# A change to a kernel

A Trainium2 kernel in raw Bass. Each change is traced through the code before it is run; then its result is given, and at the end why.

## The inputs

From the reference program:

~~~python
D_MODEL = 1024
BATCH = 1
SEQ = 512
DEPTH = 2
CTX_LEN = 256
GRID_W = 64
MIX_WIDTH = D_MODEL
GLA_HEADS = 4
GLA_DV = MIX_WIDTH // 2 // GLA_HEADS
GLA_DK = GLA_DV // 2
GLA_RANK = 16
GLA_TAU = 16.0
GLA_CHUNK = 64
GLA_K_W = GLA_HEADS * GLA_DK
GLA_V_W = GLA_HEADS * GLA_DV
FOURIER_GROUPS = 4
FOURIER_WIDTH = MIX_WIDTH // 4
CONV_GROUPS = 4
CONV_WIDTH = MIX_WIDTH - GLA_V_W - FOURIER_WIDTH
CONV_K = 3
FFN_HIDDEN = -(-8 * D_MODEL // (3 * 256)) * 256
RMS_EPS = 1e-6
N_MOD = 6
STATE_COLS = GLA_K_W + GLA_V_W + 2 * GLA_RANK
IN_COLS = STATE_COLS + GLA_K_W + GLA_V_W + FOURIER_WIDTH + 3 * CONV_WIDTH
STATE_SPLITS = [GLA_K_W, GLA_K_W + GLA_V_W, GLA_K_W + GLA_V_W + GLA_RANK]
kernel_name = "hybrid_gla_fourier_conv_dit_block"
_drawn_inputs = setup_inputs
def setup_inputs(seed: int = 0) -> dict:
    key = jax.random.key(seed)
    ks = jax.random.split(key, 24)
    f32 = jnp.float32
    D = D_MODEL
    def nrm(k, shape, scale):
        return jax.random.normal(k, shape, f32) * scale
    def gain(k, shape):
        return 1.0 + 0.05 * jax.random.normal(k, shape, f32)
    return {
        "x": nrm(ks[0], (BATCH, SEQ, D), 1.0),
        "c": nrm(ks[1], (BATCH, D), 1.0),
        "ctx": nrm(ks[2], (BATCH, CTX_LEN, D), 1.0),
        "c_ctx": nrm(ks[3], (D,), 1.0),
        "w_mod": nrm(ks[4], (DEPTH, D, N_MOD * D), 0.5 * D ** -0.5),
        "b_mod": nrm(ks[5], (DEPTH, N_MOD * D), 0.02),
        "g_mix_pre": gain(ks[6], (DEPTH, D)),
        "g_mix_post": gain(ks[7], (DEPTH, D)),
        "g_ffn_pre": gain(ks[8], (DEPTH, D)),
        "g_ffn_post": gain(ks[9], (DEPTH, D)),
        "w_in": nrm(ks[10], (DEPTH, D, IN_COLS), D ** -0.5),
        "w_dec_f": nrm(ks[11], (DEPTH, GLA_RANK, GLA_K_W), GLA_RANK ** -0.5),
        "b_dec_f": nrm(ks[12], (DEPTH, GLA_K_W), 0.1),
        "w_dec_b": nrm(ks[13], (DEPTH, GLA_RANK, GLA_K_W), GLA_RANK ** -0.5),
        "b_dec_b": nrm(ks[14], (DEPTH, GLA_K_W), 0.1),
        "gla_norm_w": gain(ks[15], (DEPTH, GLA_V_W)),
        "conv_w": nrm(ks[16], (DEPTH, CONV_K, CONV_WIDTH), CONV_K ** -0.5),
        "conv_b": nrm(ks[17], (DEPTH, CONV_WIDTH), 0.02),
        "w_out": nrm(ks[18], (DEPTH, MIX_WIDTH, D), MIX_WIDTH ** -0.5),
        "w_ffn_in": nrm(ks[19], (DEPTH, D, 2 * FFN_HIDDEN), D ** -0.5),
        "w_ffn_out": nrm(ks[20], (DEPTH, FFN_HIDDEN, D), FFN_HIDDEN ** -0.5),
    }
def setup_inputs(seed=0):
    import zlib
    import numpy as np
    out = dict(_drawn_inputs(seed))
    spreads = {}
    factors = {'ctx': 2.79,
     'c_ctx': 4.06,
     'g_mix_post': 3.214,
     'g_ffn_post': 3.18,
     'b_dec_f': 4.914,
     'b_dec_b': 4.862,
     'gla_norm_w': 5.357,
     'conv_b': 8.0}
    for name, (base, spread) in spreads.items():
        noise = np.random.default_rng([zlib.crc32(name.encode()), seed]).standard_normal(out[name].shape)
        drawn = base * np.exp(spread * noise) if base else spread * noise
        out[name] = __import__('jax').numpy.asarray(drawn.astype(out[name].dtype))
    for name, factor in factors.items():
        out[name] = (out[name] * factor).astype(out[name].dtype)
    return out
~~~

## The kernel

This version passes the check below. Parts that the changes do not touch are left out, as marked.

~~~python
from contextlib import ExitStack
import numpy as np
import concourse.bass as bass
from concourse import mybir
from concourse.alu_op_type import AluOpType as ALU
F32 = mybir.dt.float32
F32R = mybir.dt.float32r
I32 = mybir.dt.int32
ACT = mybir.ActivationFunctionType
P = 128
DEPTH, D, SEQ, CTX = 2, 1024, 512, 256
TOK = SEQ + CTX
KT = D // P
TT_ALL, TT_LAT = TOK // P, SEQ // P
HEADS, DK, DV, RANK, CHUNK = 4, 64, 128, 16, 64
HID = 2816 // P
BLOCKS = (8, 8, 6)
EPS = 1e-6
LN_SET = "natural_log_exp_and_others"
KW, VW, FW = HEADS * DK, HEADS * DV, 256
C_LR = KW + VW
C_Q = C_LR + 2 * RANK
C_R = C_Q + KW
C_F = C_R + VW
C_B, C_C, C_U = C_F + FW, C_F + 2 * FW, C_F + 3 * FW
W_IN = ([("lr", 0, C_LR)] + [("k", j, j * P) for j in range(2)] + [("v", j, KW + j * P) for j in range(4)]
        + [("r", j, C_R + j * P) for j in range(4)] + [("q", j, C_Q + j * P) for j in range(2)]
        + [("f", j, C_F + j * P) for j in range(2)] + [("c", j, C_C + j * P) for j in range(2)]
        + [("u", j, C_U + j * P) for j in range(2)] + [("b", j, C_B + j * P) for j in range(2)])
STATE_NAMES = ("lr", "k", "v")
STEPS = [(0, 4), (1, 5), (0, 5), (1, 4), (0, 0), (1, 3), (0, 1), (1, 2), (0, 2), (1, 1), (0, 3), (1, 0)]
FILLS = ((5, 5, 5, 5, 5, 5), (5, 5, 4, 4))
PB, PG, PCW, PCB, PGN, PCOLS = 0, 48, 80, 86, 88, 92
def tiles_of(L):
    return (4, 5, 0, 1, 2, 3) if L == 0 else (0, 1, 2, 3)
def fill_of(L, tt):
    sizes = FILLS[0] + FILLS[1]
    at = len(FILLS[0]) * L + tiles_of(L).index(tt)
    return sum(sizes[:at]), sizes[at]
def build_order():
    order = [("start", 0, 0, 8), ("sums", 0, 0), ("start", 0, 8, 8), ("prenorm", 0, 0)]
    mod = [16]
    def mod_one(L):
        if L == 0 and mod[0] < 48:
            order.append(("mod", 0, mod[0]))
            mod[0] += 1
    for L in range(DEPTH):
        z, t, s, d = list(range(TT_ALL)), list(range(6)), list(range(12)), list(range(12))
        for x, (name, j, _) in enumerate(W_IN):
            order.append(("proj", L, x))
            mod_one(L)
            if 1 <= x <= 3:
                order.append(("z", L, z.pop(0)))
                order.append(("z", L, z.pop(0)))
            if 4 <= x <= 8:
                order.append(("turn", L, t.pop(0)))
            if x == 4:
                mod_one(L)
                order.append(("turn", L, t.pop(0)))
            if x >= 10:
                if s:
# ... lines 62 to 64 left out
        while d:
            if s:
                order.append(("suffix", L, s.pop(0)))
            mod_one(L)
            order.append(("dstate", L, d.pop(0)))
        tiles = tiles_of(L)
        for tt in tiles:
            order.append(("four", L, tt))
            mod_one(L)
        for g in (0, 1):
            order.append(("gate", L, tiles[0], g))
        for s4 in range(5 if L == 0 else 4):
            order.append(("dft", L, s4))
            mod_one(L)
        if L == 0:
            order.append(("modend", 0))
        for a, tt in enumerate(tiles):
# ... lines 82 to 103 left out
ORDER = build_order()
def chunks_of(e):
    kind, L = e[0], e[1]
    if kind == "start":
        return [("mod", L, m) for m in range(e[2], e[2] + e[3])]
    if kind == "fill":
        m, n = fill_of(L, e[2])
        return [("mod", 1, i) for i in range(m, m + n)]
    if kind == "mod":
        return [("mod", L, e[2])]
    if kind == "proj":
        return [("in", L, W_IN[e[2]][2])]
    if kind == "dft":
        return [("dft", e[2])]
    if kind == "wout":
        return [("out", L, m) for m in range(KT)]
    if kind == "ffn_in":
        out = []
        for p in range(e[3], e[3] + BLOCKS[e[2]]):
            out += [("fin", L, p), ("fin", L, HID + p)]
        return out
    if kind == "ffn_out":
        first = sum(BLOCKS[:e[2]])
        return [("fout", L, m, first, BLOCKS[e[2]]) for m in range(KT)]
    return []
def tokens(L, name=None):
    return TOK if L == 0 or name in STATE_NAMES else SEQ
def segments(T):
    return [(0, SEQ, 0)] + ([(SEQ, TOK, 1)] if T > SEQ else [])
def norm_tokens(e):
    return TOK if e[1] == 0 or (e[0] != "postnorm" and e[2] == 0) else SEQ
class Plan:
    def __init__(self):
        self.n0, self.full, self.before, self.evac, self.acc = {}, {}, {}, {}, {}
        n, used, kinds, copies, acc = 0, dict.fromkeys(("A0", "A1", "N0", "N1", "G0", "G1"), 0), {}, {}, 0
        g = 0
        for e in ORDER:
            kind, L = e[0], e[1]
            self.n0[e] = n
            n += len(chunks_of(e))
            units = []
            if kind == "start" and e[2] == 0:
                units = ["G0"]
            elif kind == "proj":
                units = [f"A{acc % 2}"]
                self.acc[e] = acc % 2
# ... lines 150 to 186 left out
            for u in units:
                used[u] += 1
            fk = kind
            if kind in ("start", "mod", "modend", "fill", "coef", "proj", "dft", "sums", "prenorm", "wout", "ffn_in",
                        "ffn_out"):
                fk = None
            if fk:
# ... lines 194 to 197 left out
    def tile_turn(L, tt):
        return tiles_of(L).index(tt) % 2
PLAN = Plan()
N_MOD0 = 16
LOW_V = (0, 3, 5, 7)
RAW, RING = 2, 4
N_CHUNKS = PLAN.total
def bass_hybrid_block(nc: bass.Bass, stream, xT, pos_row, pos_col, cols, wdec, masks, mats, wide, x_keep, out):
    with ExitStack() as ctx:
        def sb(name, shape, dt=F32, stack=None):
            return (stack or ctx).enter_context(nc.sbuf_tensor(name, shape, dt))
        def sem(name):
            return ctx.enter_context(nc.semaphore(name))
# ... lines 211 to 222 left out
        ident = sb("ident", [P, P])
        eps = sb("eps", [P, 1])
        csil = sb("csil", [P, KT, 2])
        c4 = sb("c4", [P, KT, 4], F32R)
        modT = sb("modT", [P, 48, 2])
        coef = sb("coef", [P, DEPTH, 6, KT, 2])
        dec = sb("dec", [P, 12, 4])
        start, mix, ffn = ExitStack(), ExitStack(), ExitStack()
        with start:
            raw0 = sb("raw0", [P, N_MOD0, 1024], stack=start)
        with ffn:
            y = sb("y", [P, KT, TOK], stack=ffn)
            hidden, norm = ExitStack(), ExitStack()
            with hidden:
# ... lines 237 to 246 left out
        with mix:
# ... lines 248 to 252 left out
            S = sb("S", [P, 2, 12, 2, DV], stack=mix)
            r_s = sb("r_s", [P, 4, TOK], stack=mix)
            early, late = ExitStack(), ExitStack()
            with early:
                lrT = sb("lrT", [33, TOK], stack=early)
                eu = sb("eu", [P, 2, KW], stack=early)
                vst = sb("vst", [P, 2, TOK], stack=early)
                zs = sb("zs", [P, 2, 2 * KW], stack=early)
                cgz = sb("cgz", [P, 2, TOK], stack=early)
# ... lines 262 to 264 left out
            with late:
                E = sb("E", [P, 2, 2, 3, 2, P], stack=late)
                Pm = sb("Pm", [P, 2, 2, 2, 2, P], stack=late)
                osq = sb("osq", [P, 4 * P], stack=late)
                rb = sb("rb", [P, 2, 4, P], stack=late)
        def ps(name, n):
            return ctx.enter_context(nc.psum_tensor(name, [P, n], F32))
        A = [ps("A0", 1024), ps("A1", 1024)]
        N = ps("N", 1024)
        G = [ps("G0", 512), ps("G1", 512)]
        first_in = [sem(f"first_in{j}") for j in range(N_MOD0)]
        raw_in = [sem(f"raw_in{j}") for j in range(RAW)]
        hi_done, lo_done, chunk_used = sem("hi_done"), sem("lo_done"), sem("chunk_used")
        free = {u: sem(f"free_{u}") for u in ("A0", "A1", "N0", "N1", "G0", "G1")}
# ... lines 279 to 281 left out
        x_kept, x_back, out_sent = sem("x_kept"), sem("x_back"), sem("out_sent")
# ... lines 283 to 292 left out
            sem("ssq_ready"), sem("rstd_ready"), sem("xnew_ready"), sem("sq_ready"), sem("sq_used"))
        haff_ready, hhi_ready = sem("haff_ready"), sem("hhi_ready")
        hlo_ready_p, hlo_ready_v, yn_ready = sem("hlo_ready_p"), sem("hlo_ready_v"), sem("yn_ready")
        mod_read, coef_step = sem("mod_read"), sem("coef_step")
        ghi_ready, g_ready = sem("ghi_ready"), sem("g_ready")
        dve_step, act_step = sem("dve_step"), sem("act_step")
        def col(L, at, n=1):
            return par[:, L * PCOLS + at:L * PCOLS + at + n]
        def turn(L, tt):
            return tiles_of(L).index(tt) % 2
        def nth(L, tt):
            return 6 * L + tiles_of(L).index(tt)
        def lo_wait(eng, n):
            eng.wait_ge(lo_done, n - N_MOD0 + 1)
        def read_out(eng, e):
            for u, before in PLAN.before[e]:
                eng.wait_ge(free[u], before + 1)
        def proj(L, name, j):
            return ("proj", L, [w[:2] for w in W_IN].index((name, j)))
        def pre_no(L, which):
            return 2 * L + which
        def h_wait(eng, q, k):
            behind = sum(v < k for v in LOW_V)
            if k in LOW_V:
                eng.wait_ge(hlo_ready_v, len(LOW_V) * q + behind + 1)
            else:
                eng.wait_ge(hlo_ready_p, (KT - len(LOW_V)) * q + k - behind + 1)
        def unit_of(e):
            u = PLAN.before[e][0][0]
            return G[int(u[1])][:, :]
        def o_at(b, h):
            pr, hp = divmod(h, 2)
            return A[b][:, hp * 512 + pr * P:hp * 512 + (pr + 1) * P]
        def o_all(b, mean):
            return A[b][:, :].rearrange("p (q m r) -> p q m r", q=2, m=2)[:, :, mean, :]
        def y_all(h, tt):
            return h[:, 0:4, tt * P:(tt + 1) * P].rearrange("p (r q) t -> p q r t", q=2)
# ... lines 330 to 348 left out
            def low(n, i=None):
                at = n - N_MOD0 + 1
                pool.wait_ge(hi_done, at if i is None else 4 * i + at)
                pool.tensor_tensor(w_lo[:, n % RING, :], raw[:, n % RAW, :], w_hi[:, n % RING, :].bitcast(F32),
                                   ALU.subtract).then_inc(lo_done, 1)
            def low_until(end):
                n, rounds = done[0], (end - done[0]) // 4
                if rounds > 1:
                    with pool.Fori(0, rounds, 1) as i:
                        for j in range(4):
                            low(n + j, i)
                    n += 4 * rounds
                for m in range(n, end):
                    low(m)
                done[0] = end
# ... lines 364 to 380 left out
        def _(pe):
            def unit_free(e):
                for u, before in PLAN.before[e]:
                    if before:
                        pe.wait_ge(free[u], before)
            def split_matmul(dst, n, T, k, src, first, last):
                s, (hi, lo) = n % RING, src
                wh, wl = w_hi[:, s, k * P:(k + 1) * P], w_lo[:, s, k * P:(k + 1) * P]
                for a, b, p in ((wh, hi, 0), (wh, lo, 1), (wl, hi, 2)):
                    for t0, t1, _ in segments(T):
                        m = pe.matmul(dst[:, t0:t1], a, b[:, k, t0:t1], start=(first and p == 0), stop=(last and p == 2))
                return m
            def project(dst, n, T, src, K=KT, ready=None):
                for k in range(K):
                    if ready:
                        ready(k)
                    m = split_matmul(dst, n, T, k, src, k == 0, k == K - 1)
                m.then_inc(chunk_used, 1)
            def mod_matmul(dst, n):
                for k in range(KT):
                    for w in (w_hi, w_lo):
                        m = pe.matmul(dst, w[:, n % RING, k * P:(k + 1) * P], c4[:, k, :],
                                      start=(k == 0 and w is w_hi), stop=(k == KT - 1 and w is w_lo))
                m.then_inc(chunk_used, 1)
            H = (h_hi, h_lo)
            for e in ORDER:
                kind, L = e[0], e[1]
                n0 = PLAN.n0[e]
                if kind == "start":
                    pe.wait_ge(csil_ready, 1)
                    for m in range(e[2], e[2] + e[3]):
                        pe.wait_ge(first_in[m], 16)
                        for k in range(KT):
                            mm = pe.matmul(G[0][:, 2 * m:2 * m + 2], raw0[:, m, k * P:(k + 1) * P], csil[:, k, :],
                                           start=(k == 0), stop=(k == KT - 1))
                        mm.then_inc(chunk_used, 1)
                elif kind == "mod":
                    if e[2] == 16:
                        pe.wait_ge(c_ready, 1)
                    unit_free(e)
                    lo_wait(pe, n0)
                    mod_matmul(N[:, 4 * e[2]:4 * e[2] + 4], n0)
                elif kind == "fill":
                    b = turn(L, e[2])
                    unit_free(("o", L, e[2]))
                    for j in range(len(chunks_of(e))):
                        lo_wait(pe, n0 + j)
                        mod_matmul(A[b][:, 4 * j:4 * j + 4], n0 + j)
                elif kind == "proj":
                    name, j, _ = W_IN[e[2]]
                    unit_free(e)
                    lo_wait(pe, n0)
                    ready = (lambda k: h_wait(pe, pre_no(L, 0), k)) if e[2] == 0 else None
                    project(A[PLAN.acc[e]], n0, tokens(L, name), H, ready=ready)
                elif kind == "z":
# ... lines 436 to 440 left out
                    pe.matmul(unit_of(e), lrT[0:33, tt * P:(tt + 1) * P], wd[:, :],
                              start=True, stop=True).then_inc(full["z"], 1)
                elif kind == "turn":
                    unit_free(e)
# ... lines 445 to 447 left out
                    for tt in range(TT_ALL):
                        m = pe.transpose(G[tt // 4][:, (tt % 4) * P:(tt % 4 + 1) * P], src[:, tt * P:(tt + 1) * P], ident[:, :])
                    m.then_inc(full["turn"], 1)
                elif kind == "suffix":
                    g, tt = STEPS[e[2]]
# ... lines 453 to 483 left out
                elif kind == "dft":
# ... lines 485 to 494 left out
                    for ch in range(2):
                        dst = A[ch][:, SEQ:TOK] if ctx_part else A[ch][:, 0:SEQ]
                        for a, tt in enumerate(tts):
                            for part in range(2):
# ... lines 499 to 502 left out
                                for p, (l, r) in enumerate(((lhs[0], w_hi), (lhs[0], w_lo), (lhs[1], w_hi))):
                                    m = pe.matmul(dst, l, r[:, s, o:o + w], start=(first and p == 0), stop=(last and p == 2))
                    m.then_inc(chunk_used, 1)
                elif kind == "gate":
                    tt, g = e[2], e[3]
# ... lines 508 to 513 left out
                elif kind == "score":
                    tt = e[2]
                    b = turn(L, tt)
                    unit_free(e)
                    pe.wait_ge(qk_ready, 2 * (nth(L, tt) + 1))
                    for g in range(2):
                        for pr in range(2):
                            for hp in range(2):
                                row = slice(hp * 64, hp * 64 + 64)
                                o = hp * 512 + (g * 2 + pr) * P
                                m = pe.matmul(N[:, o:o + P], E[row, b, g, 1, pr, :], E[row, b, g, 0, pr, :], start=True, stop=True)
                    m.then_inc(full["score"], 1)
                elif kind == "o":
                    tt = e[2]
                    b = turn(L, tt)
                    unit_free(e)
                    pe.wait_ge(mod_read, nth(L, tt) + 1)
                    read_out(pe, ("score", L, tt))
                    read_out(pe, ("dstate", L, 11))
                    for h in range(HEADS):
# ... lines 534 to 543 left out
                elif kind == "msq":
                    b = turn(L, e[2])
                    pe.wait_ge(osq_ready, nth(L, e[2]) + 1)
                    for hp in range(2):
                        m = pe.matmul(A[b][:, hp * 512 + 256:hp * 512 + 512], one_v[:, :], osq[:, hp * 256:(hp + 1) * 256],
                                      start=True, stop=True)
                    m.then_inc(full["msq"], 1)
                elif kind == "wout":
                    T = tokens(L)
                    pe.wait_ge(ylo_ready, 6 * L + len(tiles_of(L)))
                    read_out(pe, ("dft", L, 0))
                    pe.wait_ge(conv_ready, 2 * (L + 1))
                    with pe.Fori(0, KT // 4, 1) as i:
                        for j in range(4):
                            pe.wait_ge(lo_done, 4 * i + (n0 + j - N_MOD0 + 1))
                            pe.wait_ge(free[f"A{j % 2}"], 2 * i + (PLAN.acc[e][j % 2] + j // 2))
                            project(A[j % 2], n0 + j, T, H)
                elif kind == "ffn_in":
                    T, nb = tokens(L), BLOCKS[e[2]]
                    tile = (lambda k: h_wait(pe, pre_no(L, 1), k)) if e[2] == 0 else None
                    with pe.Fori(0, nb // 2, 1) as i:
                        for j in range(4):
                            pe.wait_ge(lo_done, 4 * i + (n0 + j - N_MOD0 + 1))
                            pe.wait_ge(free[f"A{j % 2}"], 2 * i + (PLAN.acc[e][j % 2] + j // 2))
                            project(A[j % 2], n0 + j, T, H, ready=tile if j == 0 else None)
                elif kind == "ffn_out":
                    T = tokens(L)
                    last = 1 + HID * L + sum(BLOCKS[:e[2] + 1])
                    pe.wait_ge(g_ready, last - 1)
                    def ready(k):
                        if k == BLOCKS[e[2]] - 1:
                            pe.wait_ge(g_ready, last)
# ... lines 576 to 596 left out
        def _(act):
            steps = [0]
            def link(ins):
                steps[0] += 1
                ins.then_inc(act_step, 1)
                act.wait_ge(act_step, steps[0])
            def high(n, i=None, per=4):
                if n >= N_CHUNKS:
                    return
                r = 16 * ((n - N_MOD0) // RAW + 1)
                act.wait_ge(raw_in[n % RAW], r if i is None else (16 * per // RAW) * i + r)
                src = raw[:, n % RAW, :]
                if n >= N_MOD0 + RING:
                    act.wait_ge(chunk_used, n - RING + 1 if i is None else per * i + (n - RING + 1))
                act.activation(w_hi[:, n % RING, :], src, ACT.Copy).then_inc(hi_done, 1)
            def normalise(e, T, dst, parts, eps_col):
                for (a, b, u) in parts:
                    act.activation(dst[:, a:b], N[:, a:b], ACT.Ln, bias=eps_col).then_inc(free[u], 1)
                read_out(act, e)
                return act.activation(dst[:, 0:T], dst[:, 0:T], ACT.Exp, scale=-0.5)
# ... lines 617 to 621 left out
            for dst, src in ((mask, masks), (mat, mats), (chan, wide[:, 0:256]), (one_d, wide[:, 256:384]),
                             (one_v, wide[:, 384:512]), (ident, wide[:, 512:640])):
                act.dma_start(dst[:], src).then_inc(consts_in, 16)
            act.dma_start(wd[:, :], wdec[:, 0, :]).then_inc(wd_in, 16)
            act.wait_ge(par_in, 16)
            act.activation(csil[:, :, :], par[:, DEPTH * PCOLS:DEPTH * PCOLS + 16].rearrange("p (v k) -> p k v", v=2),
                           ACT.Silu).then_inc(csil_ready, 1)
            act.wait_ge(csil_ready, 1)
            act.activation(c4[:, :, 0:2], csil[:, :, :], ACT.Copy).then_inc(c4hi_ready, 1)
            act.preload_act_table_set(LN_SET)
            act.wait_ge(eps_set, 1)
            for e in ORDER:
                kind, L = e[0], e[1]
                n0, nc_ = PLAN.n0[e], len(chunks_of(e))
                if kind in ("mod", "fill"):
                    for j in range(nc_):
                        high(n0 + j + RING)
                elif kind == "proj":
                    name, j, _ = W_IN[e[2]]
                    T = tokens(L, name)
                    high(n0 + RING)
# ... lines 643 to 648 left out
                    src = A[PLAN.acc[e]]
                    act.wait_ge(chunk_used, n0 + 1)
                    if name == "v" and j >= 2:
                        act.wait_ge(full["turn"], 6 * L + j + 1)
                    dst = {"lr": lrT[0:32, 0:T], "k": kT[:, j % 2, 0:T], "v": vst[:, j % 2, 0:T], "q": qT[:, j % 2, 0:T],
                           "f": uF[:, j % 2, 0:T], "c": cgz[:, j % 2, 0:T], "b": bg[:, j % 2, 0:T], "r": r_s[:, j, 0:T]}[name]
# ... lines 655 to 668 left out
                elif kind == "turn":
                    j = e[2]
                    act.wait_ge(full["turn"], PLAN.full[e])
                    dst = ktok[:, :, j * P:(j + 1) * P] if j < 2 else vtok[:, :, (j - 2) * P:(j - 1) * P]
                    for half, (a, b) in enumerate(((0, 4), (4, 6))):
# ... lines 674 to 686 left out
                elif kind == "dft":
                    high(n0 + RING)
                    if e[2] == 0:
                        for j in range(2):
                            act.wait_ge(conv_f, 2 * L + j + 1)
                            act.activation(h_hi[:, 6 + j, 0:tokens(L)], bg[:, j, 0:tokens(L)], ACT.Copy).then_inc(conv_hi, 1)
                    if e[2] == (3 if L else 4):
                        act.wait_ge(chunk_used, n0 + 1)
                        for ch in range(2):
                            act.activation(h_hi[:, 4 + ch, 0:tokens(L)], A[ch][:, 0:tokens(L)], ACT.Copy).then_inc(four_hi, 1)
                elif kind == "gate":
                    tt, g = e[2], e[3]
# ... lines 699 to 701 left out
                    if nth(L, tt) - 6 * L >= 2:
                        act.wait_ge(full["o"], 6 * L + tiles_of(L).index(tt) - 1)
                    elif tiles_of(L).index(tt) == 0:
                        read_out(act, ("dstate", L, 11))
# ... lines 706 to 710 left out
                elif kind == "o":
                    b = turn(L, e[2])
                    act.wait_ge(full["o"], PLAN.full[e])
                    if tiles_of(L).index(e[2]) >= 1:
                        act.wait_ge(full["msq"], nth(L, e[2]))
                    act.activation(osq[:, :].rearrange("p (q r) -> p q r", q=2), o_all(b, 0), ACT.Square).then_inc(osq_ready, 1)
                elif kind == "msq":
# ... lines 718 to 725 left out
                    act.wait_ge(yg_ready, q + 1)
                    act.activation(y_all(h_hi, e[2]), rb[:, b, :, :].rearrange("p (q r) t -> p q r t", q=2), ACT.Copy).then_inc(yhi_ready, 1)
                elif kind == "wout":
                    act.wait_ge(ylo_ready, 6 * L + len(tiles_of(L)))
                    for k in range(0, KT, 4):
                        act.dma_start(x[:, k:k + 4, :], x_keep[:, k:k + 4, :]).then_inc(x_back, 16)
                    with act.Fori(0, KT // 4, 1) as i:
                        for j in range(4):
                            high(n0 + j + RING, i)
                elif kind == "ffn_in":
# ... lines 736 to 739 left out
                    with act.Fori(0, nb // 2, 1) as i:
                        for q in range(2):
                            c = n0 + 2 * q
                            high(c + RING, i)
                            act.wait_ge(chunk_used, 4 * i + (c + 1))
                            act.wait_ge(g_ready, 2 * i + (p0 + q + 1))
                            act.activation(sil[:, 0:T], A[0][:, 0:T], ACT.Silu).then_inc(free["A0"], 1)
                            high(c + 1 + RING, i)
                            act.wait_ge(free["A1"], 2 * i + (PLAN.acc[e][1] + q + 1))
                            act.activation(g_hi[:, bass.ds(2 * i + q, 1), 0:T], sqb[:, 0:1, 0:T], ACT.Copy).then_inc(ghi_ready, 1)
                elif kind == "ffn_out":
                    if n0 + KT + RING > N_CHUNKS:
# ... lines 752 to 757 left out
                elif kind == "postnorm":
                    T = norm_tokens(e)
# ... lines 760 to 768 left out
                elif kind == "sums":
                    T = norm_tokens(e)
# ... lines 771 to 785 left out
                elif kind == "prenorm":
                    q = pre_no(L, e[2])
                    for k in range(KT):
                        act.wait_ge(haff_ready, KT * q + k + 1)
                        T = norm_tokens(e)
# ... lines 791 to 799 left out
        def _(dve):
            steps = [0]
            def link(ins):
                steps[0] += 1
                ins.then_inc(dve_step, 1)
                dve.wait_ge(dve_step, steps[0])
            dve.memset(eps[:, :], EPS).then_inc(eps_set, 1)
            dve.memset(coef[:, 0, 0, 0, :], 0.0).then_inc(g_ready, 1)
            dve.wait_ge(c4hi_ready, 1)
            dve.tensor_tensor(c4[:, :, 2:4], csil[:, :, :], c4[:, :, 0:2].bitcast(F32), ALU.subtract).then_inc(c_ready, 1)
            def gather(L, a, b, src):
                for v in range(2):
                    m = dve.tensor_tensor(modT[:, a:b, v], src[:, :, v], col(L, PB + a, b - a), ALU.add)
                if src.shape[2] == 4:
                    link(m)
                    m = dve.tensor_tensor(modT[:, a:b, :], modT[:, a:b, :], src[:, :, 2:4], ALU.add)
                return m
            def coefficients(L, a, b):
                for w in range(a // KT, b // KT):
                    src = modT[:, w * KT:(w + 1) * KT, :]
                    for v in range(2):
                        if w % 3 == 0:
                            m = dve.tensor_copy(coef[:, L, w, :, v], src[:, :, v])
                        else:
                            gain = col(L, PG + KT * {1: 0, 2: 1, 4: 2, 5: 3}[w], KT)
                            m = dve.scalar_tensor_tensor(coef[:, L, w, :, v], src[:, :, v], 1.0 if w % 3 == 1 else 0.0,
                                                         gain, ALU.add, ALU.mult)
                m.then_inc(coef_step, 1)
            for e in ORDER:
                kind, L = e[0], e[1]
                n0 = PLAN.n0[e]
                if kind == "start" and e[2] == 0:
                    dve.wait_ge(x_in, 64)
                    for k in range(KT):
                        p = posr[:, k, :].rearrange("p (r c) -> p r c", c=1).to_broadcast([P, 8, 64]) if k < 4 else \
                            posc[:, k - 4:k - 3, :].to_broadcast([P, 8, 64])
                        xk = x[:, k, 0:SEQ].rearrange("p (r c) -> p r c", r=8)
                        dve.tensor_tensor(xk, xk, p, ALU.add).then_inc(xnew_ready, 1)
                elif kind == "start":
                    dve.wait_ge(chunk_used, N_MOD0)
                    gather(0, 0, 16, G[0][:, 0:32].rearrange("p (m v) -> p m v", v=2)).then_inc(free["G0"], 1)
                    dve.wait_ge(free["G0"], 1)
                    coefficients(0, 0, 16)
                    dve.wait_ge(coef_step, 1)
                elif kind == "modend":
                    at = [x for x in ORDER if x[0] == "mod"][-1]
                    dve.wait_ge(chunk_used, PLAN.n0[at] + 1)
                    gather(0, 16, 48, N[:, 64:192].rearrange("p (m v) -> p m v", v=4)).then_inc(free["N0"], 1)
                    dve.wait_ge(free["N0"], PLAN.before[("mod", 0, 16)][0][1] + 1)
                    coefficients(0, 16, 48)
                    dve.wait_ge(coef_step, 2)
                elif kind == "fill":
                    m, n = fill_of(L, e[2])
                    dve.wait_ge(chunk_used, n0 + n)
                    src = A[turn(L, e[2])][:, 0:4 * n].rearrange("p (m v) -> p m v", v=4)
                    gather(1, m, m + n, src).then_inc(mod_read, 1)
                elif kind == "coef":
                    dve.wait_ge(mod_read, 6 * L + len(tiles_of(L)))
                    coefficients(1, *((24, 48) if L else (0, 24)))
                    dve.wait_ge(coef_step, 3 + L)
                elif kind == "proj":
                    name, j, _ = W_IN[e[2]]
                    T = tokens(L, name)
# ... lines 863 to 867 left out
                    if name == "u":
                        read_out(dve, proj(L, "c", j))
                        dve.wait_ge(chunk_used, n0 + 1)
                        m = dve.tensor_tensor(cgz[:, j, 0:T], cgz[:, j, 0:T], A[PLAN.acc[e]][:, 0:T], ALU.mult)
                        m.then_inc(free[f"A{PLAN.acc[e]}"], 1)
# ... lines 873 to 883 left out
                elif kind == "z":
# ... lines 885 to 890 left out
                    m = dve.scalar_tensor_tensor(ls[:, tt, :], unit_of(e), 0.0, zs[:, b, :], ALU.min, ALU.subtract)
                    m.then_inc(free[PLAN.before[e][0][0]], 1)
                elif kind == "suffix":
                    g, tt = STEPS[e[2]]
# ... lines 895 to 924 left out
                elif kind == "dft":
                    T = tokens(L)
# ... lines 927 to 974 left out
                elif kind in ("wout", "ffn_out"):
                    T = tokens(L)
# ... lines 977 to 1007 left out
                            dve.tensor_tensor(sil[:, 0:T], sil[:, 0:T], A[1][:, 0:T], ALU.mult).then_inc(free["A1"], 1)
# ... lines 1009 to 1012 left out
                elif kind == "postnorm":
                    T = norm_tokens(e)
# ... lines 1015 to 1027 left out
                elif kind == "prenorm":
                    T = norm_tokens(e)
                    q = pre_no(L, e[2])
                    dve.wait_ge(rstd_ready, 2 * q + 1)
                    def low(k):
                        dve.wait_ge(hhi_ready, KT * q + k + 1)
                        for t0, t1, v in segments(T):
                            m = dve.scalar_tensor_tensor(h_lo[:, k, t0:t1], y[:, k, t0:t1], coef[:, L, 3 * e[2], k, v:v + 1],
                                                         h_hi[:, k, t0:t1].bitcast(F32), ALU.add, ALU.subtract)
                        m.then_inc(hlo_ready_v, 1)
# ... lines 1038 to 1045 left out
def stream_layout(a):
    out = np.zeros((N_CHUNKS, P, 1024), np.float32)
    ang = lambda n: 2 * np.pi * (np.outer(np.arange(n), np.arange(n)) % n) / n
    dft = {}
    for n in (SEQ, CTX):
        s = 1.0 / np.sqrt(n * 64.0)
        dft[n] = (np.cos(ang(n)) * s, -np.sin(ang(n)) * s)
    def tile(w, k0, K, m):
        return w[k0 * P:(k0 + K) * P, m:m + P].reshape(K, P, -1).transpose(1, 0, 2)
    for e in ORDER:
# ... lines 1056 to 1071 left out
def constants():
# ... lines 1073 to 1076 left out
    before, after = same & (s_ <= t_), same & (s_ >= t_)
# ... lines 1078 to 1085 left out
        chan[r, g * 64:g * 64 + 64] = np.cos(a)
        chan[r, P + g * 64:P + g * 64 + 64] = np.sin(a)
    wide = np.concatenate([chan, np.full((P, P), 1.0 / D), np.full((P, P), 1.0 / DV), np.eye(P),
                           ], 1)
    rows = SEQ // 64
    row, c = np.repeat(np.arange(rows, dtype=np.float32), 64), np.tile(np.arange(64, dtype=np.float32), rows)
    quarter = D // 4
# ... lines 1093 to 1096 left out
def feature_major(a):
    return np.ascontiguousarray(a.T.reshape(-1, P, a.shape[0]).transpose(1, 0, 2))
def kernel(**inputs):
# ... lines 1100 to 1104 left out
    masks, mats, wide, pos = constants()
    column = lambda v: v.reshape(-1, P).T
    cols = []
    for L in range(DEPTH):
# ... lines 1109 to 1112 left out
    for L in range(DEPTH):
# ... lines 1114 to 1128 left out
    args = [nc.dram_tensor(k, v.shape, _mybir.dt.from_np(v.dtype), kind="ExternalInput").ap() for k, v in arrays.items()]
    args.append(nc.dram_tensor("x_keep", (P, KT, TOK), F32, kind="Internal").ap())
    args.append(nc.dram_tensor("out_0_dram", (P, KT, SEQ), F32, kind="ExternalOutput").ap())
# ... lines 1132 to 1136 left out
~~~

## The check

Each version is built for the chip and then run in the instruction-level simulator with its race detector on. The run must end, and the outputs must be finite and agree with the reference within bounds. A version can fail by a data race, a semaphore race, a deadlock, NaN or inf, wrong values, a read of memory that it has not written, or a refusal by the build. The simulator fills memory that was never written with NaN and refuses most reads of bytes that still belong to an earlier tile.

## Change 1, to the kernel above

~~~diff
--- before.py
+++ after.py
@@ -29,7 +29,8 @@
         + [("u", j, C_U + j * P) for j in range(2)] + [("b", j, C_B + j * P) for j in range(2)])
 STATE_NAMES = ("lr", "k", "v")
 STEPS = [(0, 4), (1, 5), (0, 5), (1, 4), (0, 0), (1, 3), (0, 1), (1, 2), (0, 2), (1, 1), (0, 3), (1, 0)]
-FILLS = ((5, 5, 5, 5, 5, 5), (5, 5, 4, 4))
+MC = 66
+FILLS = ((5, 5, 5, 5, 5, 5), (5, 5, 5, 3))
 PB, PG, PCW, PCB, PGN, PCOLS = 0, 48, 80, 86, 88, 92
 def tiles_of(L):
     return (4, 5, 0, 1, 2, 3) if L == 0 else (0, 1, 2, 3)
@@ -37,25 +38,31 @@
     sizes = FILLS[0] + FILLS[1]
     at = len(FILLS[0]) * L + tiles_of(L).index(tt)
     return sum(sizes[:at]), sizes[at]
+def before_fill(L, tt):
+    return (FILLS[0] + FILLS[1])[len(FILLS[0]) * L + tiles_of(L).index(tt) - 1]
 def build_order():
     order = [("start", 0, 0, 8), ("sums", 0, 0), ("start", 0, 8, 8), ("prenorm", 0, 0)]
     mod = [16]
-    def mod_one(L):
-        if L == 0 and mod[0] < 48:
-            order.append(("mod", 0, mod[0]))
-            mod[0] += 1
+    def mods(L, n):
+        if L == 0:
+            if mod[0] > 16:
+                order.append(("mturn", 0) + before[0])
+            if mod[0] < 48:
+                before[0] = (mod[0], n)
+                order.append(("mod", 0, mod[0], n))
+                mod[0] += n
+    before = [None]
     for L in range(DEPTH):
         z, t, s, d = list(range(TT_ALL)), list(range(6)), list(range(12)), list(range(12))
         for x, (name, j, _) in enumerate(W_IN):
             order.append(("proj", L, x))
-            mod_one(L)
+            mods(L, 2 if x < 11 else 1)
             if 1 <= x <= 3:
                 order.append(("z", L, z.pop(0)))
                 order.append(("z", L, z.pop(0)))
             if 4 <= x <= 8:
                 order.append(("turn", L, t.pop(0)))
             if x == 4:
-                mod_one(L)
                 order.append(("turn", L, t.pop(0)))
             if x >= 10:
                 if s:
@@ -65,17 +72,15 @@
         while d:
             if s:
                 order.append(("suffix", L, s.pop(0)))
-            mod_one(L)
             order.append(("dstate", L, d.pop(0)))
         tiles = tiles_of(L)
         for tt in tiles:
             order.append(("four", L, tt))
-            mod_one(L)
+        mods(L, 0)
         for g in (0, 1):
             order.append(("gate", L, tiles[0], g))
         for s4 in range(5 if L == 0 else 4):
             order.append(("dft", L, s4))
-            mod_one(L)
         if L == 0:
             order.append(("modend", 0))
         for a, tt in enumerate(tiles):
@@ -110,7 +115,7 @@
         m, n = fill_of(L, e[2])
         return [("mod", 1, i) for i in range(m, m + n)]
     if kind == "mod":
-        return [("mod", L, e[2])]
+        return [("mod", L, e[2] + j) for j in range(e[3])]
     if kind == "proj":
         return [("in", L, W_IN[e[2]][2])]
     if kind == "dft":
@@ -143,7 +148,7 @@
             n += len(chunks_of(e))
             units = []
             if kind == "start" and e[2] == 0:
-                units = ["G0"]
+                units = ["G0", "A0", "A1"]
             elif kind == "proj":
                 units = [f"A{acc % 2}"]
                 self.acc[e] = acc % 2
@@ -187,7 +192,7 @@
             for u in units:
                 used[u] += 1
             fk = kind
-            if kind in ("start", "mod", "modend", "fill", "coef", "proj", "dft", "sums", "prenorm", "wout", "ffn_in",
+            if kind in ("start", "mod", "mturn", "modend", "fill", "coef", "proj", "dft", "sums", "prenorm", "wout", "ffn_in",
                         "ffn_out"):
                 fk = None
             if fk:
@@ -223,13 +228,15 @@
         ident = sb("ident", [P, P])
         eps = sb("eps", [P, 1])
         csil = sb("csil", [P, KT, 2])
-        c4 = sb("c4", [P, KT, 4], F32R)
+        c4 = sb("c4", [P, KT, MC], F32R)
+        sel = sb("sel", [4, 2])
         modT = sb("modT", [P, 48, 2])
         coef = sb("coef", [P, DEPTH, 6, KT, 2])
         dec = sb("dec", [P, 12, 4])
         start, mix, ffn = ExitStack(), ExitStack(), ExitStack()
         with start:
             raw0 = sb("raw0", [P, N_MOD0, 1024], stack=start)
+            mrow0 = sb("mrow0", [2, N_MOD0 * P], stack=start)
         with ffn:
             y = sb("y", [P, KT, TOK], stack=ffn)
             hidden, norm = ExitStack(), ExitStack()
@@ -255,6 +262,7 @@
             early, late = ExitStack(), ExitStack()
             with early:
                 lrT = sb("lrT", [33, TOK], stack=early)
+                mrow = sb("mrow", [4, 2 * P], stack=early)
                 eu = sb("eu", [P, 2, KW], stack=early)
                 vst = sb("vst", [P, 2, TOK], stack=early)
                 zs = sb("zs", [P, 2, 2 * KW], stack=early)
@@ -266,6 +274,7 @@
                 E = sb("E", [P, 2, 2, 3, 2, P], stack=late)
                 Pm = sb("Pm", [P, 2, 2, 2, 2, P], stack=late)
                 osq = sb("osq", [P, 4 * P], stack=late)
+                frow = sb("frow", [4, 5 * P], stack=late)
                 rb = sb("rb", [P, 2, 4, P], stack=late)
         def ps(name, n):
             return ctx.enter_context(nc.psum_tensor(name, [P, n], F32))
@@ -293,7 +302,8 @@
             sem("ssq_ready"), sem("rstd_ready"), sem("xnew_ready"), sem("sq_ready"), sem("sq_used"))
         haff_ready, hhi_ready = sem("haff_ready"), sem("hhi_ready")
         hlo_ready_p, hlo_ready_v, yn_ready = sem("hlo_ready_p"), sem("hlo_ready_v"), sem("yn_ready")
-        mod_read, coef_step = sem("mod_read"), sem("coef_step")
+        mod_read, coef_step, mrow_ready, mod_turned = sem("mod_read"), sem("coef_step"), sem("mrow_ready"), sem("mod_turned")
+        sel_in, c4_zero = sem("sel_in"), sem("c4_zero")
         ghi_ready, g_ready = sem("ghi_ready"), sem("g_ready")
         dve_step, act_step = sem("dve_step"), sem("act_step")
         def col(L, at, n=1):
@@ -399,9 +409,18 @@
             def mod_matmul(dst, n):
                 for k in range(KT):
                     for w in (w_hi, w_lo):
-                        m = pe.matmul(dst, w[:, n % RING, k * P:(k + 1) * P], c4[:, k, :],
+                        m = pe.matmul(dst, c4[:, k, :], w[:, n % RING, k * P:(k + 1) * P],
                                       start=(k == 0 and w is w_hi), stop=(k == KT - 1 and w is w_lo))
                 m.then_inc(chunk_used, 1)
+            def mod_turn(dst, rows, sums):
+                for j in range(rows.shape[1] // P):
+                    m = pe.matmul(dst[:, 2 * j:2 * j + 2], rows[:, j * P:(j + 1) * P], sums, start=True, stop=True)
+                return m
+            mrows = [0]
+            def mod_turn_next(dst, src, n):
+                mrows[0] += 1
+                pe.wait_ge(mrow_ready, mrows[0])
+                return mod_turn(dst, src[:, 0:n * P], sel[:, :])
             H = (h_hi, h_lo)
             for e in ORDER:
                 kind, L = e[0], e[1]
@@ -411,21 +430,38 @@
                     for m in range(e[2], e[2] + e[3]):
                         pe.wait_ge(first_in[m], 16)
                         for k in range(KT):
-                            mm = pe.matmul(G[0][:, 2 * m:2 * m + 2], raw0[:, m, k * P:(k + 1) * P], csil[:, k, :],
-                                           start=(k == 0), stop=(k == KT - 1))
+                            mm = pe.matmul(A[m // 8][0:2, (m % 8) * P:(m % 8 + 1) * P], csil[:, k, :],
+                                           raw0[:, m, k * P:(k + 1) * P], start=(k == 0), stop=(k == KT - 1))
                         mm.then_inc(chunk_used, 1)
+                    if e[2] == 0:
+                        pe.wait_ge(sel_in, 16)
+                    h = e[2] // 8
+                    pe.wait_ge(free[f"A{h}"], 1)
+                    mod_turn(G[0][:, 2 * e[2]:2 * e[2] + 16], mrow0[:, h * 1024:(h + 1) * 1024],
+                             sel[0:2, :]).then_inc(mod_turned, 1)
                 elif kind == "mod":
                     if e[2] == 16:
                         pe.wait_ge(c_ready, 1)
-                    unit_free(e)
-                    lo_wait(pe, n0)
-                    mod_matmul(N[:, 4 * e[2]:4 * e[2] + 4], n0)
+                        unit_free(e)
+                    for j in range(e[3]):
+                        lo_wait(pe, n0 + j)
+                        mod_matmul(N[0:MC, 256 + j * P:256 + (j + 1) * P], n0 + j)
+                elif kind == "mturn":
+                    mm = mod_turn_next(N[:, 2 * e[2]:2 * (e[2] + e[3])], mrow, e[3])
+                    if e[2] + e[3] == 48:
+                        mm.then_inc(mod_turned, 1)
                 elif kind == "fill":
                     b = turn(L, e[2])
                     unit_free(("o", L, e[2]))
-                    for j in range(len(chunks_of(e))):
+                    m, n = fill_of(L, e[2])
+                    if e[2] != tiles_of(L)[0]:
+                        mod_turn_next(A[b][:, 896:896 + 2 * before_fill(L, e[2])], frow, before_fill(L, e[2]))
+                    for j in range(n):
                         lo_wait(pe, n0 + j)
-                        mod_matmul(A[b][:, 4 * j:4 * j + 4], n0 + j)
+                        mod_matmul(A[b][0:MC, j * P:(j + 1) * P], n0 + j)
+                elif kind == "coef":
+                    pe.wait_ge(free["N0"], PLAN.before[("score", L, tiles_of(L)[-1])][0][1] + 1)
+                    mod_turn_next(N[:, 0:2 * FILLS[L][-1]], frow, FILLS[L][-1]).then_inc(mod_turned, 1)
                 elif kind == "proj":
                     name, j, _ = W_IN[e[2]]
                     unit_free(e)
@@ -527,7 +563,9 @@
                     tt = e[2]
                     b = turn(L, tt)
                     unit_free(e)
-                    pe.wait_ge(mod_read, nth(L, tt) + 1)
+                    pe.wait_ge(mrow_ready, mrows[0] + 1)
+                    if nth(L, tt):
+                        pe.wait_ge(mod_read, nth(L, tt))
                     read_out(pe, ("score", L, tt))
                     read_out(pe, ("dstate", L, 11))
                     for h in range(HEADS):
@@ -623,19 +661,29 @@
                              (one_v, wide[:, 384:512]), (ident, wide[:, 512:640])):
                 act.dma_start(dst[:], src).then_inc(consts_in, 16)
             act.dma_start(wd[:, :], wdec[:, 0, :]).then_inc(wd_in, 16)
+            act.dma_start(sel[:, :], wide[0:4, 640:642]).then_inc(sel_in, 16)
             act.wait_ge(par_in, 16)
             act.activation(csil[:, :, :], par[:, DEPTH * PCOLS:DEPTH * PCOLS + 16].rearrange("p (v k) -> p k v", v=2),
                            ACT.Silu).then_inc(csil_ready, 1)
             act.wait_ge(csil_ready, 1)
+            act.wait_ge(c4_zero, 1)
             act.activation(c4[:, :, 0:2], csil[:, :, :], ACT.Copy).then_inc(c4hi_ready, 1)
             act.preload_act_table_set(LN_SET)
             act.wait_ge(eps_set, 1)
             for e in ORDER:
                 kind, L = e[0], e[1]
                 n0, nc_ = PLAN.n0[e], len(chunks_of(e))
-                if kind in ("mod", "fill"):
-                    for j in range(nc_):
+                if kind == "start":
+                    h = e[2] // 8
+                    act.wait_ge(chunk_used, n0 + nc_)
+                    act.activation(mrow0[:, h * 1024:(h + 1) * 1024], A[h][0:2, :], ACT.Copy).then_inc(free[f"A{h}"], 1)
+                elif kind == "mod" or kind == "fill":
+                    for j in range(nc_ - 1):
                         high(n0 + j + RING)
+                    act.wait_ge(chunk_used, n0 + nc_)
+                    rows = N[0:4, 256:256 + nc_ * P] if kind == "mod" else A[turn(L, e[2])][0:4, 0:nc_ * P]
+                    act.activation((mrow if kind == "mod" else frow)[:, 0:nc_ * P], rows, ACT.Copy).then_inc(mrow_ready, 1)
+                    high(n0 + nc_ - 1 + RING)
                 elif kind == "proj":
                     name, j, _ = W_IN[e[2]]
                     T = tokens(L, name)
@@ -726,6 +774,7 @@
                     act.wait_ge(yg_ready, q + 1)
                     act.activation(y_all(h_hi, e[2]), rb[:, b, :, :].rearrange("p (q r) t -> p q r t", q=2), ACT.Copy).then_inc(yhi_ready, 1)
                 elif kind == "wout":
+                    act.wait_ge(mod_turned, 4 + L)
                     act.wait_ge(ylo_ready, 6 * L + len(tiles_of(L)))
                     for k in range(0, KT, 4):
                         act.dma_start(x[:, k:k + 4, :], x_keep[:, k:k + 4, :]).then_inc(x_back, 16)
@@ -804,16 +853,16 @@
                 ins.then_inc(dve_step, 1)
                 dve.wait_ge(dve_step, steps[0])
             dve.memset(eps[:, :], EPS).then_inc(eps_set, 1)
+            dve.memset(c4[:, :, :].bitcast(F32), 0.0).then_inc(c4_zero, 1)
             dve.memset(coef[:, 0, 0, 0, :], 0.0).then_inc(g_ready, 1)
             dve.wait_ge(c4hi_ready, 1)
             dve.tensor_tensor(c4[:, :, 2:4], csil[:, :, :], c4[:, :, 0:2].bitcast(F32), ALU.subtract).then_inc(c_ready, 1)
             def gather(L, a, b, src):
+                src = src.rearrange("p (m v) -> p m v", v=2)
                 for v in range(2):
                     m = dve.tensor_tensor(modT[:, a:b, v], src[:, :, v], col(L, PB + a, b - a), ALU.add)
-                if src.shape[2] == 4:
-                    link(m)
-                    m = dve.tensor_tensor(modT[:, a:b, :], modT[:, a:b, :], src[:, :, 2:4], ALU.add)
                 return m
+            fills_before = sum(e[0] == "mod" for e in ORDER)
             def coefficients(L, a, b):
                 for w in range(a // KT, b // KT):
                     src = modT[:, w * KT:(w + 1) * KT, :]
@@ -836,24 +885,27 @@
                         xk = x[:, k, 0:SEQ].rearrange("p (r c) -> p r c", r=8)
                         dve.tensor_tensor(xk, xk, p, ALU.add).then_inc(xnew_ready, 1)
                 elif kind == "start":
-                    dve.wait_ge(chunk_used, N_MOD0)
-                    gather(0, 0, 16, G[0][:, 0:32].rearrange("p (m v) -> p m v", v=2)).then_inc(free["G0"], 1)
+                    dve.wait_ge(mod_turned, 2)
+                    gather(0, 0, 16, G[0][:, 0:32]).then_inc(free["G0"], 1)
                     dve.wait_ge(free["G0"], 1)
                     coefficients(0, 0, 16)
                     dve.wait_ge(coef_step, 1)
                 elif kind == "modend":
-                    at = [x for x in ORDER if x[0] == "mod"][-1]
-                    dve.wait_ge(chunk_used, PLAN.n0[at] + 1)
-                    gather(0, 16, 48, N[:, 64:192].rearrange("p (m v) -> p m v", v=4)).then_inc(free["N0"], 1)
-                    dve.wait_ge(free["N0"], PLAN.before[("mod", 0, 16)][0][1] + 1)
+                    dve.wait_ge(mod_turned, 3)
+                    gather(0, 16, 48, N[:, 32:96]).then_inc(free["N0"], 1)
+                    dve.wait_ge(free["N0"], PLAN.before[("mod", 0, 16, 2)][0][1] + 1)
                     coefficients(0, 16, 48)
                     dve.wait_ge(coef_step, 2)
                 elif kind == "fill":
                     m, n = fill_of(L, e[2])
-                    dve.wait_ge(chunk_used, n0 + n)
-                    src = A[turn(L, e[2])][:, 0:4 * n].rearrange("p (m v) -> p m v", v=4)
-                    gather(1, m, m + n, src).then_inc(mod_read, 1)
+                    dve.wait_ge(mrow_ready, fills_before + nth(L, e[2]) + 1)
+                    if e[2] != tiles_of(L)[0]:
+                        p = before_fill(L, e[2])
+                        gather(1, m - p, m, A[turn(L, e[2])][:, 896:896 + 2 * p]).then_inc(mod_read, 1)
                 elif kind == "coef":
+                    m, n = fill_of(L, tiles_of(L)[-1])
+                    dve.wait_ge(mod_turned, 4 + L)
+                    gather(1, m, m + n, N[:, 0:2 * n]).then_inc(mod_read, 1)
                     dve.wait_ge(mod_read, 6 * L + len(tiles_of(L)))
                     coefficients(1, *((24, 48) if L else (0, 24)))
                     dve.wait_ge(coef_step, 3 + L)
@@ -1086,7 +1138,7 @@
         chan[r, g * 64:g * 64 + 64] = np.cos(a)
         chan[r, P + g * 64:P + g * 64 + 64] = np.sin(a)
     wide = np.concatenate([chan, np.full((P, P), 1.0 / D), np.full((P, P), 1.0 / DV), np.eye(P),
-                           ], 1)
+                           np.tile(np.eye(2), (64, 1))], 1)
     rows = SEQ // 64
     row, c = np.repeat(np.arange(rows, dtype=np.float32), 64), np.tile(np.arange(64, dtype=np.float32), rows)
     quarter = D // 4
~~~

### Trace

1. The hunks in order.
   - Constants: `MC = 66`; the second `FILLS` row becomes (5,5,5,3); `before_fill` is added.
   - Order: `mods` emits groups of 2 or 1 modulation chunks, each followed later by an `mturn`.
   - Plan: `start` now takes G0, A0 and A1; `mod` carries `e[3]` chunks.
   - SBUF: `c4` widens to 66 columns; `sel`, `mrow0` (start stack), `mrow` (early) and `frow` (late) are new.
   - Semaphores: `mrow_ready`, `mod_turned`, `sel_in`, `c4_zero`.
   - PE: `c4` or `csil` becomes the stationary operand and the weights move. Rows land in N[0:66,256:512] or A[b][0:66,0:640], and small matmuls against `sel` turn them. `coef` gains a PE part in N bank 0. `o` has new waits.
   - ACT: copies rows to SBUF in `start`, `mod` and `fill`; `wout` waits on `mod_turned`.
   - DVE: `c4` memset, two-column gathers, new waits.
   - Host: `wide` gains two columns.

2. Does the count of modulation chunks still close? `W_IN` has 1+2+4+4+2+2+2+2+2 = 21 entries. x = 0..10 gives 22 chunks and x = 11..20 gives 10, so 16+32 = 48. The last group is (47,1). `mods(L, 0)` then adds only `("mturn",0,47,1)`, whose 47+1 = 48 raises `mod_turned`. The first key is `("mod",0,16,2)`, which `modend` uses. The fills give 30+18 = 48.

3. Is the algebra the same? `pe.matmul(dst, c4[:, k, :], w...)` gives out[r, col] = sum c4[:,r]·w. Rows 0,1 hold the high part and 2,3 the low part. `sel` is rows 0..3 of `np.tile(np.eye(2), (64, 1))`: [1,0],[0,1],[1,0],[0,1]. So `rows.T @ sel` sums high and low per v into columns 2j, 2j+1. `gather` reads (m v) with v=2. At start only two rows and `sel[0:2]` take part. Shapes: K=4, M=128, N=2, fp32 in PSUM, all legal. Whether `wide` has other consumers among the left-out lines is not visible; its columns 0..639 do not move.

4. Are `c4` columns 4..65 written and ordered? The memset raises `c4_zero`, ACT waits 1 before writing 0:2 and raises `c4hi_ready`, DVE waits that before writing 2:4 and raises `c_ready`, and PE waits `c_ready`. The chain covers every column. The memset writes through an F32 view; zero needs no rounding.

5. Start phase. PE puts m=0..7 in A0[0:2, m*128...], each group inside one bank. `chunk_used` reaches 8, ACT copies and raises `free[A0]` to 1, PE waits 1 and turns into G0[:,0:16]. The second half uses A1, `chunk_used` 16, G0[:,16:32], `mod_turned` 2. DVE waits 2. `sel_in` comes from a DMA issued before ACT blocks. The Plan counts A0 and A1 as used once, so the first `proj` on A0 waits `free` 1 through `unit_free`. Hidden code sets `PLAN.acc` for `wout`; its printed use matches a used-count, which follows the new start.

6. PSUM in the mod loop. First trip: chunks n0, n0+1 go to N columns 256..511 of bank 0. ACT waits `chunk_used` n0+2 and reads N[0:4,256:512]. PE's next N0 access from this path is `mturn`, after `mrow_ready`, so ACT's read is complete. It writes N[:,32:36], then the next mod overwrites 256 on. A middle trip (38,1) turns into 76:78; the last one turns into 94:96. By the Trainium skill's PSUM page, `first_mm` clears bits, not data, over the bank and quadrants written. The turned columns therefore survive, and no accumulation group is open across a turn.

7. Can `mrow` be overwritten early? ACT writes it after the next mod's `chunk_used`. That matmul follows `mturn` on PE, and the Trainium skill's TensorE page states that matmuls start and complete in program order. The read is finished.

8. Does the last `mturn` read `mrow` after a late tensor covers it? `mrow` lies at early offset 3072, under `E` (12288 bytes). `mturn` precedes both first gates in ORDER. The lines writing `E` are partly left out, but its values depend on gate matmuls issued after `mturn` on PE. Nothing printed breaks this.

9. `frow` at late offset 3·4096+8192+2048 = 22528 lies beside the tail of early, now 22528 bytes plus hidden lines 262-264. ACT first writes it at a fill, after its own in-order waits on `conv_f` at dft 0 and `read_out(("dstate",L,11))` at the first gate. The conv readers up to `conv_f` and the state readers are then finished.

10. Fill counts. With M mod groups, `mrow_ready` ends at M+10. PE consumes M + 5+1 + 3+1 = M+10. DVE waits M+nth+1. `mod_read`: five fills plus coef give 6, then three plus coef give 10; `coef` waits 6L+len = 6 and 10. `o` waits `nth`: tile 1 needs 1, layer 1 tile 0 needs 6, tile 1 needs 7, each already supplied by gathers not behind that `o`.

11. Fill bank contention. The turn goes to A[b][:,896:906], chunk j=4 to 512:640 in the same bank. DVE reads 896 only after ACT's copy raises `mrow_ready`; `o` waits both that and the gather. No engines overlap in the bank.

12. Coef in N bank 0: PE waits the last score's `free["N0"]`, DVE waits `mod_turned` 4 or 5. Could a later N writer overtake the gather? DVE finishes it behind `mod_read` before its wout work, on which the post-norm sums depend. `frow`'s last read is covered for ACT by `mod_turned` in `wout`, for DVE by its coef wait.

13. Deadlock? At a fill ACT's last `high` formerly waited for the same `chunk_used` n0+n, so the copy adds no earlier blocking. At a mod, PE needs weights up to n0+nc-1, all produced four chunks ahead; `mturn` needs only the previous copy.

14. `mrow0` sits at bytes 65536..73727 of the start stack, over ffn and mix memory. Its last read is a PE turn after `chunk_used` 16. A write to a mix tensor over the second half of `mrow0`, such as `r_s`, guarded by `chunk_used` 16 alone would race, but such a line is not printed. Printed writers there follow `mod_turned` or a later PE matmul. Growth elsewhere: `c4` +1984 bytes, `sel` 8, `mrow` 1024, `frow` 2560; the total cannot be formed.

15. No fault follows from the printed lines. The riskiest new access is the DVE gather of A[b][:,896:...], closed by the `mrow_ready` wait and by `o`'s `mod_read` wait. The remaining doubt is `mrow0`'s overlap and the unseen space total. The forecast is a pass.

Verdict before the run: it passes the check (chance of passing: 73 in 100).

### Result

The version passed the check.

## Why change 1 passed

A near version failed with a data race:

~~~text
RaceCondition: Single-core race (core 0)
WRITE(x) without proper synchronization with prior op READ(frow) which is PE instruction #2704, but this WRITE is only synchronized with PE instructions through #2703. The current op is SDMA packets on HWDGE queue of Activation (qActDynamicHW) engines 0,1,2,3,4,5,6,7,8,9,10,11,12,13,14,15 (#16 on engine 0).
Prior Instruction I-3371 :  PE Matmult wait:S[mrow_ready]>=27 out=[dt.float32@N_set:[[1024, 128], [1, 2]]] in=[dt.float32@sel_set:[[2, 4], [1, 2]], dt.float32@frow_set:[[640, 4], [1, 128]]] start_tensor_calc=True stop_tensor_calc=True tile_size=(32, 128) tile_position=(0, 0) 
[cut]
~~~

From that version to this one:

~~~diff
--- before.py
+++ after.py
@@ -775,4 +775,5 @@
                     act.activation(y_all(h_hi, e[2]), rb[:, b, :, :].rearrange("p (q r) t -> p q r t", q=2), ACT.Copy).then_inc(yhi_ready, 1)
                 elif kind == "wout":
+                    act.wait_ge(mod_turned, 4 + L)
                     act.wait_ge(ylo_ready, 6 * L + len(tiles_of(L)))
                     for k in range(0, KT, 4):
~~~

The weakest place is the end of `frow`'s life. It is declared on the `late` stack, and in `wout` ACT issues `act.dma_start(x[:, k:k + 4, :], x_keep[:, k:k + 4, :])`. The message shows that the bytes of `x` overlap those of `frow`; the declaration of `x` is not printed.

The last reader of `frow` in a layer is PE's turn in `coef`: `mod_turn_next(N[:, 0:2 * FILLS[L][-1]], frow, FILLS[L][-1]).then_inc(mod_turned, 1)`. The near version's DMA was ordered with PE only through #2703, while the read is #2704, so the wait on `ylo_ready` did not cover that turn. The logged `mrow_ready` >= 27 fits layer 0: 11 + 10 = 21 `mod` groups, then 5 turns in fills, then the coef turn, is 27.

The added `act.wait_ge(mod_turned, 4 + L)` closes it. The increments are two in `start`, one at the last `mturn` and one per `coef`, so 4 and 5 are reached only when the turn of layer 0 or layer 1 is complete. The increment sits on the last matmul, and by the Trainium skill's TensorE page matmuls complete in program order. The deciding rule comes from the message: a write needs an order after the last read of the bytes it reuses. The kernel before the change has no `frow`.

On a chip. No chip run of this version is shown, and a pass in the simulator leaves that open.

The trace in hindsight. The forecast was right. Step 12 decided it: `frow`'s last read is "covered for ACT by `mod_turned` in `wout`". It did not name the reload of `x` as the write at stake, and step 15 ranked the gather of `A[b]` as riskiest instead. Recounts agree: 48 chunks, late offset 22528, `mrow0` at 65536..73727, `mrow_ready` total 21 + 10 = 31. Steps 9, 12 and 14 leaned partly on left-out lines; the pass settles, for the simulator, the overlap of `mrow0` and the space total left open in step 14.

To carry over. When a change adds an SBUF staging buffer on a reused stack, find its last reader, here a PE matmul, and check that each later writer of those bytes, including a DMA that reloads another tensor, is ordered after that reader, for instance by a wait on its increment.
